# A change to a kernel

A Trainium2 kernel in Tile. Each change is traced through the code before it is run; then its result is given, and at the end why.

## The inputs

From the reference program:

~~~python
D_MODEL = 1024
BATCH = 1
SEQ = 4096
DEPTH = 1
D_MIX = D_MODEL
NORM_EPS = 1e-6
GLA_HEADS = 4
GLA_DK = 64
GLA_DV = 128
GLA_KW = GLA_HEADS * GLA_DK
GLA_VW = GLA_HEADS * GLA_DV
GLA_GATE_RANK = 16
GLA_TAU = 16.0
GLA_CHUNK = 64
RWKV_HEAD = 64
RWKV_W = D_MIX - GLA_VW
RWKV_HEADS = RWKV_W // RWKV_HEAD
RWKV_DECAY_RANK = 64
RWKV_A_RANK = 64
RWKV_GN_EPS = 64e-5
GLA_SPLITS = (GLA_KW, GLA_KW, GLA_VW, GLA_GATE_RANK, GLA_VW)
RWKV_SHIFT_SPLITS = (RWKV_W, RWKV_W, RWKV_W, RWKV_DECAY_RANK, RWKV_A_RANK)
GLA_IN = sum(GLA_SPLITS)
RWKV_SHIFT_W = sum(RWKV_SHIFT_SPLITS)
RWKV_IN = RWKV_SHIFT_W + RWKV_W
IN_WIDTH = GLA_IN + RWKV_IN
kernel_name = "hymba_gla_rwkv7_hybrid"
_drawn_inputs = setup_inputs
def setup_inputs(seed: int = 0) -> dict:
    key = jax.random.key(seed)
    ks = jax.random.split(key, 20)
    n = jax.random.normal
    L = DEPTH
    return {
        "x": n(ks[0], (BATCH, SEQ, D_MODEL), jnp.float32),
        "norm_w": 1.0 + 0.05 * n(ks[1], (L, D_MODEL), jnp.float32),
        "w_in": n(ks[2], (L, D_MODEL, IN_WIDTH), jnp.float32) * D_MODEL ** -0.5,
        "gla_gate_up": n(ks[3], (L, GLA_GATE_RANK, GLA_KW), jnp.float32) * GLA_GATE_RANK ** -0.5,
        "gla_gate_bias": 0.1 * n(ks[4], (L, GLA_KW), jnp.float32),
        "gla_norm_w": 1.0 + 0.05 * n(ks[5], (L, GLA_DV), jnp.float32),
        "rwkv_mu": jax.random.uniform(ks[6], (L, RWKV_SHIFT_W), jnp.float32),
        "rwkv_w0": jax.random.uniform(ks[7], (L, RWKV_W), jnp.float32, -6.0, -1.0),
        "rwkv_w_up": 0.1 * n(ks[8], (L, RWKV_DECAY_RANK, RWKV_W), jnp.float32),
        "rwkv_a0": 0.1 * n(ks[9], (L, RWKV_W), jnp.float32),
        "rwkv_a_up": 0.1 * n(ks[10], (L, RWKV_A_RANK, RWKV_W), jnp.float32),
        "rwkv_k_k": 0.85 + 0.05 * n(ks[11], (L, RWKV_W), jnp.float32),
        "rwkv_k_a": 1.0 + 0.05 * n(ks[12], (L, RWKV_W), jnp.float32),
        "rwkv_r_k": 0.1 * n(ks[13], (L, RWKV_HEADS, RWKV_HEAD), jnp.float32),
        "rwkv_ln_w": 1.0 + 0.05 * n(ks[14], (L, RWKV_W), jnp.float32),
        "rwkv_ln_b": 0.02 * n(ks[15], (L, RWKV_W), jnp.float32),
        "w_out": n(ks[16], (L, D_MIX, D_MODEL), jnp.float32) * D_MIX ** -0.5,
        "final_norm_w": 1.0 + 0.05 * n(ks[17], (D_MODEL,), jnp.float32),
    }
def setup_inputs(seed=0):
    import zlib
    import numpy as np
    out = dict(_drawn_inputs(seed))
    spreads = {}
    factors = {'gla_gate_bias': 3.511,
     'gla_norm_w': 2.685,
     'rwkv_w_up': 4.182,
     'rwkv_a0': 4.006,
     'rwkv_k_k': 3.057,
     'rwkv_k_a': 2.926,
     'rwkv_ln_w': 3.357,
     'rwkv_ln_b': 7.878}
    for name, (base, spread) in spreads.items():
        noise = np.random.default_rng([zlib.crc32(name.encode()), seed]).standard_normal(out[name].shape)
        drawn = base * np.exp(spread * noise) if base else spread * noise
        out[name] = __import__('jax').numpy.asarray(drawn.astype(out[name].dtype))
    for name, factor in factors.items():
        out[name] = (out[name] * factor).astype(out[name].dtype)
    return out
~~~

## The kernel

This version passes the check below. Parts that the changes do not touch are left out, as marked.

~~~python
import math
from contextlib import ExitStack
import concourse.bass as bass
import concourse.tile as tile
from concourse import bass_isa, mybir
from concourse.masks import make_identity
from concourse._compat import with_exitstack
F32 = mybir.dt.float32
F16 = mybir.dt.float16
I32 = mybir.dt.int32
U8 = mybir.dt.uint8
AF = mybir.ActivationFunctionType
ALU = mybir.AluOpType
AX = mybir.AxisListType
PSUM = bass.MemoryType.PSUM
DRAM = bass.MemoryType.DRAM
P = 128
DM = 1024
KT = 8
TB = 512
C = 64
NW = {"r": 4, "g": 3, "o": 2}
NSA = 1
# ... lines 24 to 31 stand in the diff
NC = TB // C
DECAY = math.exp(-0.5)
W_WA = 0
W_R, W_RK, W_RV, W_RG = 1, 5, 9, 13
W_Q, W_K, W_V, W_GG = 17, 19, 21, 25
NWT = 29
# ... lines 38 to 48 left out
PK_FN = 52
NPK = 60
CK_BONES = 0
CK_GONES = 32
CK_C64 = 64
CK_MC = 128
# ... lines 55 to 61 stand in the diff
    nc.scalar.preload_act_table_set("exp_and_others")
    NT = out.shape[1]
    NB = NT // TB
    one = ctx.enter_context(tc.tile_pool(name="one", bufs=1))
    wp = ctx.enter_context(tc.tile_pool(name="wp", bufs=1))
    big = ctx.enter_context(tc.tile_pool(name="big", bufs=1))
    un = ctx.enter_context(tc.tile_pool(name="un", bufs=1))
    rt = ctx.enter_context(tc.tile_pool(name="rt", bufs=1))
    dr = ctx.enter_context(tc.tile_pool(name="dr", bufs=1, space=DRAM))
    psp = ctx.enter_context(tc.tile_pool(name="psp", bufs=1, space=PSUM))
    TABLES = ("pkt", "scl", "invs", "hinv", "mu_s", "omu_s", "carry", "wosc", "woinv", "gnh")
    now = [0.0]
    streams = []
    ready, used, busy = {}, {}, {}
    def parts(ap):
        if ap.tensor.name.rsplit("_", 1)[0] in TABLES:
            return []
        if ap.space == DRAM:
            return [(ap.tensor.name, 0)]
        a = ap.start_partition()
        return [(ap.tensor.name, h) for h in range(a // 64, (a + ap.shape[0] - 1) // 64 + 1)]
    def place(eng, t, d):
        q = busy.setdefault(eng, [])
        while q and q[0][1] < now[0] - 100:
            q.pop(0)
        i = 0
        for i, (a, e) in enumerate(q):
            if t + d <= a:
                break
            t = max(t, e)
        else:
            i = len(q)
        q.insert(i, (t, t + d))
        return t
# ... lines 96 to 100 left out
            clock[0], clock[1] = w, 0.0
        return 1 if clock[2] else 2
    def account(eng, out, ins, d, lag, cols=0):
        rdy = lambda k: (lambda r: r[0] - 0.1 if r[1] == eng and eng in "VSG" else r[0])(ready.get(k, (0.0, "")))
        t = max([0.0] + [rdy(k) for a in ins for k in parts(a)]
# ... lines 106 to 125 stand in the diff
        psum = any(a.space == PSUM for a in ins)
        if eng == "V":
            fast = len(big) == 1 and not psum and op in ("tensor_scalar", "tensor_copy", "tensor_scalar_mul", "tensor_scalar_max")
            return 0.068 + 0.06 * (few > 0) + n / (1920 if fast else 960)
        if eng == "G":
            return 0.42 if op == "partition_all_reduce" else 0.11 + 0.07 * few + n * (2.13 if len(big) > 1 else 0.95) / 960
        t = table[0]
        if f in (AF.Ln, AF.Exp, AF.Tanh):
            table[0] = int(f == AF.Ln)
        return (0.052 if psum else 0.094) + n / 1200 + 0.09 * (few > 0) + 1.2 * (t != table[0])
    class Engine:
        def __init__(self, name, eng):
            self.name, self.eng = name, eng
        def __getattr__(self, op):
# ... lines 140 to 165 stand in the diff
        for x in what:
            if isinstance(x, tuple):
                r = ring.get((x[0], F32))
                for i in range(x[1] if r else 0):
                    y = r[1][(r[0] + i) % len(r[1])]
                    t = max([t] + [used.get(k, 0.0) for k in parts(y)])
            else:
                t = max([t] + [ready.get(k, (0.0, ""))[0] for k in parts(x)])
        return t + EL
    def spawn(gen, prio):
        streams.append([prio, 0.0, None, gen])
    def run():
        while streams:
            can = [s for s in streams if s[2] is None or s[2]()]
            go = [s for s in can if s[1] <= now[0]]
# ... lines 181 to 187 stand in the diff
                streams.remove(s)
                continue
            s[1], s[2] = (now[0], y) if callable(y) else (y, None)
    V, S, G, T, D = (Engine(n, e) for n, e in (("V", nc.vector), ("S", nc.scalar), ("G", nc.gpsimd), ("T", nc.tensor), ("D", nc.sync)))
    ring = {}
    def sb(pool, shape, dt, tag, bufs=1):
        key = (tag, dt)
        if key not in ring:
            ring[key] = [0, [pool.tile(shape, dt, tag=f"{tag}_{i}", name=f"{tag}_{i}") for i in range(bufs)]]
        r = ring[key]
        t = r[1][r[0] % len(r[1])]
        r[0] += 1
        return t
    def tmp():
        return sb(rt, [P, TB], F32, "xr", NXR)
    f4 = lambda t: t.rearrange("p (c t) -> p c t", c=4)
    f3 = lambda t: t.rearrange("p (c t) -> p c t", c=NC)
    xp = [[sb(big, [P, 2, 2, TB], F16, f"x16_{i}_{k}") for k in range(KT // 2)] for i in range(2)]
    x16 = [[x[k // 2][:, k % 2] for k in range(KT)] for x in xp]
    mfree = {k: [sb(big, [P, TB], F32, f"mg{k}{i}") for i in range(n)] for k, n in NM.items()}
    xfirst = (mfree["g"] + mfree["r"])[:KT]
    wot = lambda: sb(wp, [P, 2, KT, P], F16, "wo", NW["o"])
    for k in range(KT):
        D.dma_start(xfirst[k], xT[P * k:P * k + P, 0:TB])
    pkt = sb(one, [P, NPK], F32, "pkt")
    D.dma_start(pkt, pk)
    mc = sb(one, [P, 4, P], U8, "mc")
    mg = sb(one, [P, 4, P], U8, "mg")
    bones = sb(one, [P, 32], F32, "bones")
    gones = sb(one, [P, 32], F32, "gones")
    c64 = sb(one, [P, 64], F32, "c64")
    smask = sb(one, [P, TB], U8, "smask")
    gmask = sb(one, [P, TB], U8, "gmask")
# ... lines 221 to 226 stand in the diff
    D.dma_start(wuat, wua)
    gupt = sb(one, [P, 256], F32, "gupt")
    G.memset(gupt, 0.0)
    for g in range(4):
        D.dma_start(gupt[32 * g:32 * g + 16, :], gup)
    half_p = sb(one, [P, 12], F32, "half_p")
    V.tensor_scalar_mul(half_p, pkt[:, PK_W0:PK_W0 + 12], 0.5)
    hka = sb(one, [P, 8], F32, "hka")
    V.tensor_scalar_mul(hka[:, 0:4], pkt[:, PK_KA:PK_KA + 4], 0.5)
    V.tensor_scalar(hka[:, 4:8], pkt[:, PK_KA:PK_KA + 4], -0.5, 1.0, ALU.mult, ALU.add)
    omu = sb(one, [P, 13], F32, "omu")
    V.tensor_scalar(omu, pkt[:, PK_MU:PK_MU + 13], -1.0, 1.0, ALU.mult, ALU.add)
    mu_s = sb(one, [P, 13], F32, "mu_s")
# ... lines 240 to 249 left out
    NBUF = 2
# ... lines 251 to 253 left out
    TT = [sb(un, [P, NC, 64], F32, f"TT{i}") for i in range(NBUF)]
# ... lines 255 to 267 left out
    def absmax_scale(src, s_out, i_out, junk=None):
        m = sb(rt, [P, 2], F32, "am", 4)
        if junk is None:
            V.tensor_reduce(m[:, 0:1], src, op=ALU.max, axis=AX.XY if len(src.shape) == 3 else AX.X, apply_absolute_value=True)
        else:
            S.activation(junk, src, AF.Abs, accum_out=m[:, 0:1])
        G.partition_all_reduce(m[:, 1:2], m[:, 0:1], P, bass_isa.ReduceOp.absmax)
        pow2(m[:, 1:2], s_out, i_out)
    raws = [xp[1][i].rearrange("p k a t -> p (k a t)").bitcast(F32).rearrange("p (k t) -> p k t", k=KT) for i in range(4)]
    hls = [wot(), wot()]
    wdr = [dr.tile([2, P, KT, P], F16, tag=f"wdr{i}", name=f"wdr{i}") for i in range(NWT + KT)]
# ... lines 279 to 281 left out
    woinv = sb(one, [P, KT], F32, "woinv")
# ... lines 283 to 285 left out
        S.activation(h, src, AF.Copy, scale=sc)
        V.scalar_tensor_tensor(l, src, sc, h, ALU.mult, ALU.subtract)
    def get_w(i, st="g"):
        if i not in split_done:
            yield lambda: i in split_done
        if st == "o":
            if done["W"] < NWT + KT:
                yield lambda: done["W"] == NWT + KT
            w = wot()
            w = [w[:, 0], w[:, 1]]
        else:
            w = [sb(wp, [P, KT, P], F16, "w" + st, NW[st]) for _ in range(2)]
        for a in range(2):
            D.dma_start(w[a], wdr[i][a])
        return w
    def load_raw(n, i):
        D.dma_start(raws[n % 4], wt[i] if i < NWT else wo[i - NWT])
    def split_w(n, i):
# ... lines 304 to 309 left out
        else:
            iv = invs[:, i:i + 1]
# ... lines 312 to 334 left out
    def newton(src, mul, add, mx, st):
        v = sb(rt, [P, P], F32, "nv" + NEWTON[st])
        y = sb(rt, [P, P], F32, "ny" + st)
        t = sb(rt, [P, P], F32, "nt" + NEWTON[st])
        if mx is not None:
            V.tensor_scalar_max(v, src, mx)
        else:
            V.tensor_scalar(v, src, mul, add, ALU.mult, ALU.add)
        V.tensor_scalar(t.bitcast(I32), v.bitcast(I32), 1, None, ALU.logical_shift_right)
        V.tensor_scalar(y.bitcast(I32), t.bitcast(I32), -1.0, float(0x5F1FFFF9), ALU.mult, ALU.add)
        for a, c in ((-0.703952253, 1.681913948), (-0.5, 1.5000003)):
            V.tensor_tensor(t, y, y, ALU.mult)
            V.scalar_tensor_tensor(t, t, a, v, ALU.mult, ALU.mult)
            V.scalar_tensor_tensor(y, t, c, y, ALU.add, ALU.mult)
        return y
    def stat_mm(ps, ones, src, first=True, last=True):
        for g in range(4):
            T.matmul(ps[32 * g:32 * g + 32, 0:P], lhsT=ones, rhs=src[:, P * g:P * g + P], start=first, stop=last)
    def bcast(rows, heads, o, st):
        d = sb(dr, [heads, 4, P], F32, "bcd" + st, 2)
        if heads == 2:
            D.dma_start(d.rearrange("h g t -> g h t"), rows[0:P:16])
        else:
# ... lines 358 to 365 stand in the diff
        banks.extend(held.pop(st, []))
    def need(st, n=1):
        rel(st)
        while True:
            if len(banks) < n:
                yield lambda: len(banks) >= n
            banks.sort(key=bank_free)
            if len(banks) >= n and bank_free(banks[n - 1]) <= now[0]:
                break
            if len(banks) >= n:
                yield bank_free(banks[n - 1])
        held[st] = [banks.pop(0) for _ in range(n)]
        return held[st] if n > 1 else held[st][0]
    def bank_free(t):
        return max([0.0] + [used.get(k, 0.0) for k in parts(t)])
    def x_block(b):
        acc = sb(rt, [P, TB], F32, "xacc")
        if b == 0:
            ps = yield from need("X")
        for k in range(KT):
            xr = sb(rt, [P, TB], F32, *(("xr", NXR) if b > 0 else (("rk", "rn", "E", "ta", "kf", "r", "v", "cy")[k],)))
            if b > 0:
                D.dma_start(xr, xT[P * k:P * k + P, TB * b:TB * b + TB])
            x = xr if b > 0 else xfirst[k]
            if b == 0:
                S.activation(xr, x, AF.Square)
                stat_mm(ps, gones, xr, k == 0, k == KT - 1)
            elif k == 0:
                S.activation(acc, x, AF.Square)
            else:
                S.activation(xr, x, AF.Square)
                G.tensor_tensor(acc, acc, xr, ALU.add)
        if b > 0:
            yield after(acc)
# ... lines 400 to 408 stand in the diff
                t = sb(rt, [P, TB], F32, "xr", NXR)
                D.dma_start(t, xT[P * k:P * k + P, TB * b:TB * b + TB])
            else:
                t = xfirst[k]
            V.scalar_tensor_tensor(t, t, nwx[:, k:k + 1], rb, ALU.mult, ALU.mult)
# ... lines 414 to 427 stand in the diff
        S.copy(a[:, 0:1], carry[:, j:j + 1])
        S.activation(a[:, 1:TB + 1], ps, AF.Copy, scale=mu_s[:, j:j + 1])
        V.scalar_tensor_tensor(o, ps, omu_s[:, j:j + 1], a[:, 0:TB], ALU.mult, ALU.add)
        rel("r")
        S.copy(carry[:, j:j + 1], a[:, TB:TB + 1])
        return o
    lo, hi = slice(0, 64), slice(64, 128)
    def rwkv_ab(u, p, b, xs, WA):
        de, do, nb, tt = De[u % NBUF], Do[u % NBUF], Nb[u % NBUF], TT[u % NBUF]
        cs_ = slice(P * p, P * p + P)
        tA = lambda tag, n=1: sb(rt, [P, TB], F32, tag, n)
        rk = shift((yield from proj((yield from get_w(W_RK + p, "r")), xs, "r")), 4 + p, tA("rk"))
        rn = tA("rn")
        S.activation(rn, rk, AF.Square, scale=pkt[:, PK_KK + p:PK_KK + p + 1])
        pz = yield from need("r")
        T.matmul(pz, lhsT=wuat[0:64, cs_], rhs=WA[0:64, :], start=True, stop=True)
        E = tA("E")
        S.activation(E, pz, AF.Tanh, scale=0.5, bias=half_p[:, p:p + 1])
# ... lines 446 to 450 left out
        S.activation(E, E, AF.Exp, scale=DECAY)
        EM = f3(E)
        PC = sb(rt, [P, NC, 1], F32, "PC", 3)
        V.tensor_copy(PC, EP[:, :, C:C + 1])
        pa = yield from need("r")
        T.matmul(pa, lhsT=wuat[64:128, cs_], rhs=WA[64:128, :], start=True, stop=True)
        ta = tA("ta")
        S.activation(ta, pa, AF.Tanh, scale=0.5, bias=half_p[:, 4 + p:5 + p])
        kf = tA("kf")
        G.tensor_scalar(kf, ta, hka[:, p:p + 1], hka[:, 4 + p:5 + p], ALU.mult, ALU.add)
        V.tensor_tensor(kf, kf, rk, ALU.mult)
        rel("r")
        yield after(rn)
        pst = yield from need("r")
        stat_mm(pst, bones, rn)
        bcast(newton(pst[:, 0:P], None, None, 1e-24, "a"), 2, rn, "a")
        V.scalar_tensor_tensor(rn, rk, pkt[:, PK_KK + p:PK_KK + p + 1], rn, ALU.mult, ALU.mult)
# ... lines 468 to 474 stand in the diff
            V.tensor_tensor(bk[q_, :, ok], f3(kf)[q_], EM[q_], ALU.mult)
        V.scalar_tensor_tensor(r, r, pkt[:, PK_RK + p:PK_RK + p + 1], kf, ALU.mult, ALU.mult)
        for q_, d_ in ((lo, de), (hi, do)):
            V.tensor_tensor(d_[q_, :, 0:64], f3(rn)[q_], EP[q_, :, 0:C], ALU.mult)
        for q_, ob, ok in ((lo, lo, hi), (hi, hi, lo)):
            V.scalar_tensor_tensor(bk[q_, :, ob], f3(ta)[q_], -0.5, EM[q_], ALU.mult, ALU.mult)
        v = shift((yield from proj((yield from get_w(W_RV + p, "r")), xs, "r")), 8 + p, tA("v"))
        yield after(r)
        pst = yield from need("r")
# ... lines 484 to 489 stand in the diff
        rel("r")
        yield after(bk, de, do)
        for c0 in range(0, NC, 4):
            pe, po = yield from need("r", 2)
            pe, po = f4(pe), f4(po)
            for i in range(4):
                T.matmul(pe[:, i, :], lhsT=bk[0:64, c0 + i, :], rhs=de[0:64, c0 + i, :], start=True, stop=True)
                T.matmul(po[:, i, :], lhsT=bk[64:128, c0 + i, :], rhs=do[64:128, c0 + i, :], start=True, stop=True)
            cc = slice(c0, c0 + 4)
            V.copy_predicated(nb[0:64, cc, :], mc[0:64], pe[0:64])
            V.copy_predicated(nb[64:128, cc, :], mc[64:128], po[64:128])
            V.copy_predicated(de[64:128, cc, :], mc[64:128], pe[64:128])
            V.copy_predicated(do[0:64, cc, :], mc[0:64], po[0:64])
# ... lines 503 to 514 left out
        E = V if u == 4 * NB - 1 else G
# ... lines 516 to 534 left out
        sv = sb(un, [P, NC, 2, 64], F32, "sv", 2)
        pv = (yield from need("r")).rearrange("p (c t) -> p c t", c=NC)
        for c in range(NC):
            t_ = slice(C * c, C * c + C)
            T.matmul(pv[64:128, c, :], lhsT=v[0:64, t_], rhs=c64[0:64, :], start=True, stop=True)
            T.matmul(pv[0:64, c, :], lhsT=v[64:128, t_], rhs=c64[64:128, :], start=True, stop=True)
        S.copy(sv[64:128, :, 0, :], pv[64:128])
        S.copy(sv[0:64, :, 1, :], pv[0:64])
        i = W_RG + p
        pg = yield from proj((yield from get_w(i, "r")), xs, "r")
        tg = tA("rgs", 2)
        S.activation(tg, pg, AF.Tanh, scale=hinv[:, i:i + 1])
        V.scalar_tensor_tensor(tg, tg, 1.0, pg, ALU.add, ALU.mult)
# ... lines 548 to 562 stand in the diff
                         start=True, stop=True)
        for q0 in (0, 64):
            V.tensor_copy(Vs[q0 + 32:q0 + 64], pl[q0 + 32:q0 + 64, 0])
        yield after(Vs)
        for c in range(NC):
            for q0 in (0, 64):
                T.matmul(pl[q0:q0 + 32, 1, c, :], lhsT=Vs[q0 + 32:q0 + 64, c, :], rhs=tt[q0 + 32:q0 + 64, c, 32:64],
# ... lines 570 to 575 stand in the diff
        S.copy(sv[0:64, 0, 0, :], st[0:64])
        V.tensor_copy(sv[64:128, 0, 1, :], st[64:128])
        dd = ((lo, de, 0), (hi, do, 1))
        for c in range(NC):
            pc = pbank("ch").rearrange("p (a t) -> p a t", a=8)
            for q_, d_, e in dd:
                T.matmul(pc[q_, 0, :], lhsT=d_[:, c, 0:64], rhs=sv[:, c, e, :], start=True, stop=True)
            us = sb(rt, [P, 64], F32, "us", 2)
            S.copy(us, pc[:, 0, :])
            for q_, d_, e in dd:
                T.matmul(py[q_, c, :], lhsT=sv[:, c, e, :], rhs=d_[:, c, 64:128], start=True, stop=False)
            psd = sb(rt, [P, 64], F32, "psd", 2)
            for q_, d_, e in dd:
                S.activation(psd[q_], sv[q_, c, e, :], AF.Copy, scale=PC[q_, c])
            yield after(us) + XL
            for q_, d_, e in dd:
                T.matmul(pc[q_, 1, :], lhsT=tt[q_, c, :], rhs=us[q_], start=True, stop=True)
            S.copy(sv[lo, c, 0, :], pc[lo, 1, :])
            S.copy(sv[hi, c, 1, :], pc[hi, 1, :])
            yield after(sv) + XL
            for q_, d_, e in dd:
                T.matmul(pc[q_, 2, :], lhsT=bkt[:, c, q_], rhs=sv[:, c, e, :], start=True, stop=True)
            for q_, d_, e in dd:
                T.matmul(py[q_, c, :], lhsT=sv[q_, c, e, :], rhs=nb[q_, c, 64:128], start=False, stop=True)
# ... lines 600 to 615 stand in the diff
        yield lambda: len(mfree["r"]) > 0
        mgt[4 + p] = mfree["r"].pop(0)
        V.tensor_tensor(mgt[4 + p], y, tg, ALU.mult)
        absmax(mgt, 4 + p, y)
        done["C"] += 1
    def gla_lr(xs):
        yield after(wgs, xs[KT - 1])
        pr = yield from need("G")
        for n, (a, c) in enumerate(((0, 0), (0, 1), (1, 0))):
            for k in range(2):
                for g in range(4):
                    T.matmul(pr[32 * g:32 * g + 32, :], lhsT=wgs[:, a, 2 * g + k, :], rhs=xs[2 * g + k][:, c, :],
# ... lines 628 to 630 left out
        S.activation(glr, pr, AF.Copy, scale=invs[:, NWT:NWT + 1])
# ... lines 632 to 634 left out
    def gla_proj(j, b, xs):
        n = 2 * b + j
        tG = lambda tag, n=1: sb(rt, [P, TB], F32, tag, n)
        g = gla[n] = {}
        i = W_K + j
        pkk = yield from proj((yield from get_w(i)), xs)
        yield lambda: done["GE"] > n
        ki = g["ki"] = f4(tG("ki"))
        V.scalar_tensor_tensor(ki, f4(pkk), invs[:, i:i + 1], g["bc"], ALU.mult, ALU.mult)
        i = W_Q + j
        pq = yield from proj((yield from get_w(i)), xs)
        qi = g["qi"] = f4(tG("qi"))
        V.scalar_tensor_tensor(qi, f4(pq), invs[:, i:i + 1], g["ep"], ALU.mult, ALU.mult)
        vt = g["vt"] = sb(un, [P, 4, 2 * P], F32, "vt", 1)
# ... lines 649 to 663 stand in the diff
        for e in range(2):
            i = W_GG + 2 * j + e
            pg = yield from proj((yield from get_w(i)), xs)
            yield lambda: done["GH"] >= 2 * n + e - 1
            tg = g[e] = tG("gg", 2)
            S.activation(tg, pg, AF.Tanh, scale=hinv[:, i:i + 1])
            V.scalar_tensor_tensor(tg, tg, 1.0, pg, ALU.add, ALU.mult)
            rel("g")
            done["GG"] += 1
    def gla_pair(j, b, mgt, glr):
        n = 2 * b + j
        tG = lambda tag, n=1: sb(rt, [P, TB], F32, tag, n)
# ... lines 676 to 678 left out
        T.matmul(pz, lhsT=gupt[:, P * j:P * j + P], rhs=glr, start=True, stop=True)
        bc, ep = tG("gbc"), tG("gep")
        V.tensor_scalar(bc, pz, gb, 0.0, ALU.add, ALU.min)
        S.activation(ep, pz, AF.Abs, bias=gb)
        S.activation(ep, ep, AF.Exp, scale=-1.0)
        S.activation(ep, ep, AF.Ln, bias=1.0)
# ... lines 685 to 704 left out
        kt, sm = bc, ep
# ... lines 706 to 713 left out
        for c in range(4):
            for e in range(2):
                q_ = slice(64 * e, 64 * e + 64)
# ... lines 717 to 724 left out
        S.activation(gs, t, AF.Copy, scale=nm[:, 3, 3:4])
        for e in range(2):
            h = 2 * j + e
            q_ = slice(64 * e, 64 * e + 64)
# ... lines 729 to 741 left out
            o, rs = tG("go", 2), tG("grs")
# ... lines 743 to 746 left out
            pst = yield from need("G")
# ... lines 748 to 758 left out
        S.activation(junk, mgt[k], AF.Abs, accum_out=mgt[KT][:, k:k + 1])
    def out_block(b, mgt):
        am = sb(rt, [P, 4], F32, "oam", 2)
        absmax_scale(mgt[KT], am[:, 0:1], am[:, 1:2])
        mh = x16[b % 2]
        for k in range(KT):
            S.activation(mh[k][:, 0, :], mgt[k], AF.Copy, scale=am[:, 0:1])
            V.scalar_tensor_tensor(mh[k][:, 1, :], mgt[k], am[:, 0:1], mh[k][:, 0, :], ALU.mult, ALU.subtract)
        acc = sb(rt, [P, TB], F32, "xacc")
        for n in range(KT):
            w = yield from get_w(NWT + n, "o")
            ps = yield from proj(w, mh, "o")
            iv = sb(rt, [P, 1], F32, "iv", 4)
            V.tensor_tensor(iv, am[:, 1:2], woinv[:, n:n + 1], ALU.mult)
            xr = sb(rt, [P, TB], F32, "xr", NXR)
            D.dma_start(xr, xT[P * n:P * n + P, TB * b:TB * b + TB])
            V.scalar_tensor_tensor(mgt[n], ps, iv, xr, ALU.mult, ALU.add)
            rel("o")
            if n == 0:
                S.activation(acc, mgt[n], AF.Square)
            else:
                S.activation(xr, mgt[n], AF.Square)
                G.tensor_tensor(acc, acc, xr, ALU.add)
        yield after(acc)
        pst = yield from need("o")
        stat_mm(pst, gones, acc)
        rs = sb(rt, [P, TB], F32, "xacc")
        bcast(newton(pst[:, 0:P], 1.0 / DM, 1e-6, None, "g"), 1, rs, "g")
        rel("o")
        for n in range(KT):
            V.scalar_tensor_tensor(mgt[n], mgt[n], pkt[:, PK_FN + n:PK_FN + n + 1], rs, ALU.mult, ALU.mult)
# ... lines 790 to 796 stand in the diff
    raw = sb(rt, [P, 1024], F32, "f4", 1).rearrange("p (k t) -> p k t", k=KT)[:, :, 0:16]
    D.dma_start(raw, wg)
    iv = invs[:, NWT:NWT + 1]
    absmax_scale(raw, scl[:, NWT:NWT + 1], iv)
    V.tensor_tensor(iv, iv, nwx[:, 9:10], ALU.mult)
    G.memset(wgs, 0.0)
    split(raw, scl[:, NWT:NWT + 1], wgs[:, 0, :, 0:16], wgs[:, 1, :, 0:16])
    units = {}
    mgts = [[None] * KT + [sb(one, [P, KT], F32, f"mxs{b % 3}")] for b in range(NB)]
    def masks():
        for m_, o_ in ((smask, CK_SM), (gmask, CK_GM)):
            mt = tmp()
            D.dma_start(mt, ck[:, o_:o_ + TB])
            V.tensor_copy(m_, mt)
        mtmp = tmp().rearrange("p (a i) -> p a i", a=4)[:, 0:2]
        D.dma_start(mtmp, ck[:, CK_MC:CK_MC + 256].rearrange("p (m i) -> p m i", m=2))
# ... lines 813 to 815 left out
    def stream_w():
        o = w_order()
        for n in range(4):
            load_raw(n, o[n])
        masks()
        for n, i in enumerate(o):
# ... lines 822 to 828 stand in the diff
            yield from x_block(b)
            done["X"] += 1
    def stream_a():
        for b in range(NB):
            yield lambda: done["X"] > b
            xs = x16[b % 2]
            WA = shift((yield from proj((yield from get_w(W_WA, "r")), xs, "r")), 12, sb(rt, [P, TB], F32, "wa"))
# ... lines 836 to 844 stand in the diff
            yield lambda: done["X"] > b
            for j in range(2):
                yield lambda: done["GH"] >= 4 * b + 2 * j
                yield from gla_proj(j, b, x16[b % 2])
    def stream_g():
        for b in range(NB):
            yield lambda: done["X"] > b
            glr = yield from gla_lr(x16[b % 2])
            for j in range(2):
                yield from gla_pair(j, b, mgts[b], glr)
# ... lines 855 to 867 stand in the diff
    x = np.asarray(d["x"])[0]
    w = f("w_in")
    RW = 1552
    cols = [np.r_[RW + 1536:RW + 1664]]
    for o in (RW, RW + 512, RW + 1024, RW + 1664):
# ... lines 873 to 875 left out
    kp = lambda a: np.ascontiguousarray(a.reshape(KT, P, a.shape[1]).transpose(1, 0, 2))
    wt = np.stack([kp(w[:, c]) for c in cols])
    wg = kp(w[:, 1024:1040])
    wo = np.stack([kp(f("w_out")[:, P * n:P * n + P]) for n in range(KT)])
    wua = np.concatenate([f("rwkv_w_up"), f("rwkv_a_up")], 0)
    col = lambda a: np.asarray(a).reshape(-1, P).T
    mu = f("rwkv_mu")
    pk = np.concatenate([col(mu[:1536]), col(mu[1536:]), col(f("rwkv_w0")), col(f("rwkv_a0")), col(f("rwkv_k_k")),
                         col(f("rwkv_k_a")), col(f("rwkv_r_k")), col(f("rwkv_ln_w")), col(f("rwkv_ln_b")),
                         col(f("gla_gate_bias")), col(f("gla_norm_w")), col(f("norm_w")),
                         col(d["final_norm_w"])], 1)
    i = np.arange(P)
# ... lines 888 to 899 stand in the diff
def kernel(**inputs):
    import numpy as _np
    import concourse.bacc as _bacc
    import concourse.tile as _tile
    from concourse import mybir as _mybir
# ... lines 905 to 907 left out
    for name, a in _layout(inputs).items():
        a = _np.ascontiguousarray(a)
        arrays[f"in_{name}_dram"] = a
        args.append(nc.dram_tensor(f"in_{name}_dram", a.shape, _mybir.dt.from_np(a.dtype), kind="ExternalInput").ap())
    nt = inputs["x"].shape[1]
    args.append(nc.dram_tensor("out_0_dram", (DM, nt), F32, kind="ExternalOutput").ap())
# ... lines 914 to 918 left out
~~~

## The check

Each version is built for the chip and then run in the instruction-level simulator with its race detector on. The run must end, and the outputs must be finite and agree with the reference within bounds. A version can fail by a data race, a semaphore race, a deadlock, NaN or inf, wrong values, a read of memory that it has not written, or a refusal by the build. The simulator fills memory that was never written with NaN and refuses most reads of bytes that still belong to an earlier tile. Tile gives a tile its slot at its first write; tiles of one tag take their slots in the order in which the code first writes them, while other ready work may be reordered; a deadlock over slots is found when the kernel is built.

## Change 1, to the kernel above

~~~diff
--- before.py
+++ after.py
@@ -24,8 +24,14 @@
 NXR = 2
 NEWTON = {"a": "a", "g": "a", "c": "c"}
 NM = {"g": 5, "r": 5}
-STEP = 2
-XL = 0.6
+STEP = 1
+WA_ = 1
+WB_ = 2.0
+DP = 0.05
+DO = 0.6
+SO = 0.3
+DL = 0.3
+XL = 0.1
 EL = 0.0
 PB = {"ch": 1, "y": 1}
 NBK = 6
@@ -55,7 +61,8 @@
 CK_MG = 256
 CK_SM = 384
 CK_GM = 896
-NCK = 1408
+CK_SEL = 1408
+NCK = 1536
 @with_exitstack
 def hymba_kernel(ctx, tc, xT, wt, wg, wo, wua, gup, pk, ck, out):
     nc = tc.nc
@@ -106,20 +113,43 @@
                 + [used.get(k, 0.0) for k in parts(out)]
                 + [rdy(k) for k in parts(out) if eng != "T"])
         if eng == "T":
-            t = max(t, now[0])
+            t0 = t = max(t, now[0])
             d *= tick(t)
             clock[1] += cols
             now[0] = t + d
         else:
             if eng == "D":
-                t = place("H", t, 0.63) + 1.28
+                t0 = place("H", t, 0.63)
+                t = t0 + 1.28
             t = place(eng, t, d)
+            if eng != "D":
+                t0 = t
         for a in ins:
             for k in parts(a):
                 used[k] = max(used.get(k, 0.0), t + d + (0.95 if eng == "D" else 0.1))
         for k in parts(out):
             ready[k] = (t + d + lag, eng)
+        return t0
     table = [0]
+    todo, wkey, rkey = [], {}, {}
+    def whole(ap):
+        if ap.tensor.name.rsplit("_", 1)[0] in TABLES or ap.space == DRAM:
+            return [(ap.tensor.name, 0)]
+        return parts(ap)
+    def put(t0, outs, ins, f):
+        for a in ins + outs:
+            for k in whole(a):
+                t0 = max(t0, wkey.get(k, 0.0))
+        for a in outs:
+            for k in whole(a):
+                t0 = max(t0, rkey.get(k, 0.0))
+        for a in ins:
+            for k in whole(a):
+                rkey[k] = max(rkey.get(k, 0.0), t0)
+        for a in outs:
+            for k in whole(a):
+                wkey[k] = t0
+        todo.append((t0, f))
     def cost(eng, op, ins, n, f):
         big = [a for a in ins if math.prod(a.shape[1:]) > 1 or n == 1]
         few = len(ins) - len(big)
@@ -140,26 +170,28 @@
             f = getattr(self.eng, op)
             def call(*a, **kw):
                 aps = [x for x in list(a) + list(kw.values()) if isinstance(x, bass.AP)]
+                assert aps
                 if aps:
-                    o, ins = aps[0], aps[1:]
+                    o, ins, outs = aps[0], aps[1:], aps[:1]
                     n = max(math.prod(x.shape) // max(x.shape[0], 1) for x in aps)
                     if self.name == "T":
                         r = ins[-1] if op == "matmul" else ins[0]
                         n = math.prod(r.shape) // r.shape[0] if op == "matmul" else r.shape[0]
                         n *= (4 if op == "matmul" else 2) if r.dtype == F32 else 1
                         g = {32: 0.3, 64: 0.75}.get(o.shape[0], 1.0)
-                        account("T", o, ins, g * n / 2400 + 0.0025, 0.25, n * r.shape[0] / 128)
+                        t0 = account("T", o, ins, g * n / 2400 + 0.0025, 0.25, n * r.shape[0] / 128)
                     elif self.name == "D":
                         b = math.prod(o.shape) * (2 if o.dtype == F16 else 4)
-                        account("D", o, ins, max(0.01, b / 3.6e5), 0.95)
+                        t0 = account("D", o, ins, max(0.01, b / 3.6e5), 0.95)
                     else:
                         e = kw.get("accum_out")
                         ins = [x for x in ins if x is not e]
-                        account(self.name, o, ins, cost(self.name, op, ins, n, a[2] if op == "activation" else None), 0.2)
+                        outs = [o] + ([e] if e is not None else [])
+                        t0 = account(self.name, o, ins, cost(self.name, op, ins, n, a[2] if op == "activation" else None), 0.2)
                         if e is not None:
                             for k in parts(e):
                                 ready[k] = (ready[parts(o)[0]][0] + 0.1, self.name)
-                return f(*a, **kw)
+                put(t0, outs, ins, lambda: f(*a, **kw))
             return call
     def after(*what):
         t = 0.0
@@ -181,7 +213,7 @@
             if not go:
                 now[0] = min(s[1] for s in can)
                 continue
-            s = min(go, key=lambda s: s[0])
+            s = min(go, key=lambda s: s[0]() if callable(s[0]) else s[0])
             try:
                 y = next(s[3])
             except StopIteration:
@@ -221,6 +253,8 @@
     D.dma_start(bones, ck[:, CK_BONES:CK_BONES + 32])
     D.dma_start(gones, ck[:, CK_GONES:CK_GONES + 32])
     D.dma_start(c64, ck[:, CK_C64:CK_C64 + 64])
+    sel = sb(one, [P, P], F32, "sel")
+    D.dma_start(sel, ck[:, CK_SEL:CK_SEL + P])
     ident = sb(one, [P, P], F32, "ident")
     make_identity(nc, ident)
     wuat = sb(one, [P, 512], F32, "wuat")
@@ -358,8 +392,17 @@
             D.dma_start(d[0], rows[0:P:32])
         n = P // heads
         D.dma_start(o, d.rearrange("h g t -> h (g t)").unsqueeze(1).broadcast_to((heads, n, TB)))
+    def spread(rows, ps):
+        d = sb(rt, [P, TB], F32, "rk")
+        G.memset(d, 0.0)
+        for g in range(4):
+            q_ = slice(32 * g, 32 * g + 32)
+            S.copy(d[q_, P * g:P * g + P], rows[q_])
+        yield after(d)
+        T.matmul(ps, lhsT=sel, rhs=d, start=True, stop=True)
     def pbank(tag):
         return sb(psp, [P, TB], F32, tag, PB[tag])
+    count = dict.fromkeys("rgo", 0)
     banks = [sb(psp, [P, TB], F32, f"bank{i}") for i in range(NBK)]
     held = {}
     def rel(st):
@@ -400,9 +443,13 @@
             ps = yield from need("X")
             stat_mm(ps, gones, acc)
         y = newton(ps[:, 0:P], 1.0 / DM, 1e-6, None, "g")
-        rel("X")
-        rb = sb(rt, [P, TB], F32, "xacc")
-        bcast(y, 1, rb, "x")
+        if b == 0:
+            rb = yield from need("X")
+            yield from spread(y, rb)
+        else:
+            rel("X")
+            rb = sb(rt, [P, TB], F32, "xacc")
+            bcast(y, 1, rb, "x")
         xs = x16[b % 2]
         for k in range(KT):
             if b > 0:
@@ -414,14 +461,16 @@
             S.copy(xs[k][:, 0, :], t)
             V.tensor_tensor(xs[k][:, 1, :], t, xs[k][:, 0, :], ALU.subtract)
         yield now[0]
-    def proj(w, xs, st="g"):
+        rel("X")
+    def proj(w, xs, st="g", kt=KT):
         yield after(w[0], xs[STEP - 1])
         ps = yield from need(st)
         for n, (a, c) in enumerate(((0, 0), (0, 1), (1, 0))):
-            for k in range(KT):
+            for k in range(kt):
                 if k % STEP == 0 and n + k > 0:
-                    yield after(w[a], xs[k + STEP - 1])
-                T.matmul(ps, lhsT=w[a][:, k, :], rhs=xs[k][:, c, :], start=(n == 0 and k == 0), stop=(n == 2 and k == KT - 1))
+                    yield after(w[a], xs[min(k + STEP, kt) - 1])
+                count[st] += 1
+                T.matmul(ps, lhsT=w[a][:, k, :], rhs=xs[k][:, c, :], start=(n == 0 and k == 0), stop=(n == 2 and k == kt - 1))
         return ps
     def shift(ps, j, o):
         a = sb(rt, [P, TB + 1], F32, "sa", NSA)
@@ -468,7 +517,7 @@
         V.scalar_tensor_tensor(ta, ta, 1.0, rn, ALU.add, ALU.mult)
         r = shift((yield from proj((yield from get_w(W_R + p, "r")), xs, "r")), p, tA("r"))
         bk = sb(un, [P, NC, P], F32, "bk", 2)
-        yield lambda: done["C"] >= u - 1
+        yield lambda: done["CC"] >= u - 1
         for q_, d_ in ((lo, de), (hi, do)):
             V.tensor_tensor(d_[q_, :, 64:128], f3(r)[q_], EP[q_, :, 1:C + 1], ALU.mult)
         for q_, ob, ok in ((lo, lo, hi), (hi, hi, lo)):
@@ -484,6 +533,7 @@
         stat_mm(pst, bones, r)
         brow = sb(rt, [P, P], F32, "brow", 1)
         S.copy(brow, pst[:, 0:P])
+        yield lambda: done["C"] >= u - 1
         bv = tA("bv", 2)
         bcast(brow, 2, bv, "b")
         V.tensor_tensor(bv, bv, v, ALU.mult)
@@ -548,15 +598,14 @@
         rel("r")
         units[u] = (de, do, nb, tt, sv, bk, PC, bv, tg)
         done["A"] += 1
-    def rwkv_c(p, b, mgt, st_):
-        de, do, nb, tt, sv, bkt, PC, bv, tg = st_
+    def rwkv_i(nb, tt):
         Ta = sb(rt, [P, NC, 32], F32, "Ta", 1)
         Vs = sb(rt, [P, NC, 32], F32, "Vs", 1)
         yield after(tt, nb)
         for q0 in (0, 64):
             V.transpose(Ta[q0:q0 + 32], tt[q0:q0 + 32, :, 0:32])
-        yield after(Ta, ("y", 1))
-        pl = pbank("y").rearrange("p (a c t) -> p a c t", a=2, c=NC)
+        yield after(Ta)
+        pl = (yield from need("i")).rearrange("p (a c t) -> p a c t", a=2, c=NC)
         for c in range(NC):
             for q0 in (0, 64):
                 T.matmul(pl[q0 + 32:q0 + 64, 0, c, :], lhsT=nb[q0:q0 + 32, c, 32:64], rhs=Ta[q0:q0 + 32, c, :],
@@ -570,6 +619,9 @@
                          start=True, stop=True)
         for q0 in (0, 64):
             S.copy(tt[q0:q0 + 32, :, 32:64], pl[q0:q0 + 32, 1])
+        rel("i")
+    def rwkv_c(p, b, mgt, st_):
+        de, do, nb, tt, sv, bkt, PC, bv, tg = st_
         yield after(tt, bkt, sv, ("y", 1))
         py = pbank("y").rearrange("p (c t) -> p c t", c=NC)
         st = Sst[p]
@@ -600,16 +652,28 @@
             for q_, d_, e in dd:
                 dst = sv[q_, c + 1, e, :] if c < NC - 1 else st[q_]
                 V.scalar_tensor_tensor(dst, pc[q_, 2, :], PC[q_, c], psd[q_], ALU.mult, ALU.add)
-            yield after(sv, ("ch", 1)) + XL
+            if c < NC - 1:
+                yield after(sv, ("ch", 1)) + XL
+        yield lambda: done["C"] == done["CC"]
         y = sb(rt, [P, TB], F32, "cy")
         rs = sb(rt, [P, TB], F32, "crs")
         S.copy(y, py.rearrange("p c t -> p (c t)"))
         S.activation(rs, y, AF.Square)
-        yield after(rs, ("ch", 1))
-        pst = pbank("ch")
+        done["CC"] += 1
+        spawn(rwkv_d(p, b, mgt, y, rs, bv, tg), 2.5)
+    def rwkv_d(p, b, mgt, y, rs, bv, tg):
+        yield after(rs)
+        pst = yield from need("d")
         stat_mm(pst, bones, rs)
-        bcast(newton(pst[:, 0:P], 1.0 / 64, 64e-5, None, "c"), 2, rs, "c")
+        st = newton(pst[:, 0:P], 1.0 / 64, 64e-5, None, "c")
+        if b == NB - 1 and p == 3:
+            rs = yield from need("d")
+            yield from spread(st, rs)
+        else:
+            rel("d")
+            bcast(st, 2, rs, "c")
         V.tensor_tensor(y, y, rs, ALU.mult)
+        rel("d")
         V.scalar_tensor_tensor(y, y, pkt[:, PK_LW + p:PK_LW + p + 1], bv, ALU.mult, ALU.add)
         i = W_RG + p
         G.tensor_scalar(y, y, pkt[:, PK_LB + p:PK_LB + p + 1], hinv[:, i:i + 1], ALU.add, ALU.mult)
@@ -649,15 +713,16 @@
         for m in range(2):
             i = W_V + 2 * j + m
             w = yield from get_w(i)
-            yield after(w[0], w[1])
+            yield after(w[0])
             ps = f4((yield from need("g")))
             for t in range(4):
                 for m_, (a, c) in enumerate(((0, 0), (0, 1), (1, 0))):
+                    if t + m_ > 0:
+                        yield after(w[a])
                     for k in range(KT):
+                        count["g"] += 0.25
                         T.matmul(ps[:, t, :], lhsT=xs[k][:, c, P * t:P * t + P], rhs=w[a][:, k, :],
                                  start=(m_ == 0 and k == 0), stop=(m_ == 2 and k == KT - 1))
-                    if t < 3 or m_ < 2:
-                        yield now[0]
             S.activation(vt[:, :, P * m:P * m + P], ps, AF.Copy, scale=invs[:, i:i + 1])
         rel("g")
         done["GV"] += 1
@@ -790,7 +855,61 @@
             D.dma_start(out[P * n:P * n + P, TB * b:TB * b + TB], mgt[n])
             mfree["g" if n < 4 else "r"].append(mgt[n])
         yield now[0]
-    done = dict.fromkeys(("A", "C", "G", "GE", "GV", "GG", "GH", "O", "X", "W"), 0)
+    def out_last(b, mgt):
+        am = sb(rt, [P, 6], F32, "oaml")
+        mh = x16[(b + 1) % 2]
+        def halves(ks, a):
+            absmax_scale(mgt[KT][:, ks[0]:ks[-1] + 1], am[:, a:a + 1], am[:, a + 1:a + 2])
+            for k in ks:
+                S.activation(mh[k][:, 0, :], mgt[k], AF.Copy, scale=am[:, a:a + 1])
+                V.scalar_tensor_tensor(mh[k][:, 1, :], mgt[k], am[:, a:a + 1], mh[k][:, 0, :], ALU.mult, ALU.subtract)
+        K0 = KT - 2
+        ws = [xp[b % 2][i].rearrange("p k a t -> p (k a t)").rearrange("p (n a t) -> p n a t", n=KT, a=2) for i in range(2)]
+        halves(range(K0), 0)
+        iv = sb(rt, [P, 3, KT], F32, "ivl")
+        V.tensor_scalar_mul(iv[:, 0], woinv, am[:, 1:2])
+        part = mgt[:K0] + [mfree["g"].pop(0), mfree["r"].pop(0)]
+        for n in range(KT):
+            w = yield from get_w(NWT + n, "o")
+            for i in range(2):
+                D.dma_start(ws[i][:, n], wdr[NWT + n].rearrange("a p k t -> p a k t")[:, :, K0 + i, :])
+            ps = yield from proj(w, mh, "o", K0)
+            xr = sb(rt, [P, TB], F32, "xr", NXR)
+            D.dma_start(xr, xT[P * n:P * n + P, TB * b:TB * b + TB])
+            V.scalar_tensor_tensor(part[n], ps, iv[:, 0, n:n + 1], xr, ALU.mult, ALU.add)
+        rel("o")
+        for i in range(2):
+            k = K0 + i
+            yield lambda: done["C"] >= 4 * b + 3 + i
+            halves([k], 2 + 2 * i)
+            V.tensor_scalar_mul(iv[:, 1 + i], woinv, am[:, 3 + 2 * i:4 + 2 * i])
+            yield after(mh[k])
+            if i == 1:
+                yield after(("ch", 1))
+                pst = pbank("ch")
+            sq = []
+            for n in range(KT + i):
+                if n < KT:
+                    ps = yield from need("o")
+                    for m, (a, c) in enumerate(((0, 0), (0, 1), (1, 0))):
+                        T.matmul(ps, lhsT=ws[i][:, n, a, :], rhs=mh[k][:, c, :], start=m == 0, stop=m == 2)
+                    V.scalar_tensor_tensor(part[n], ps, iv[:, 1 + i, n:n + 1], part[n], ALU.mult, ALU.add)
+                    if i == 1:
+                        xr = sb(rt, [P, TB], F32, "xr", NXR)
+                        S.activation(xr, part[n], AF.Square)
+                        sq.append(xr)
+                if i == 1 and n > 0:
+                    yield after(sq[n - 1])
+                    stat_mm(pst, gones, sq[n - 1], n == 1, n == KT)
+            rel("o")
+        rs = newton(pst[:, 0:P], 1.0 / DM, 1e-6, None, "g")
+        pb = yield from need("o")
+        yield from spread(rs, pb)
+        for n in range(KT):
+            V.scalar_tensor_tensor(part[n], part[n], pkt[:, PK_FN + n:PK_FN + n + 1], pb, ALU.mult, ALU.mult)
+            D.dma_start(out[P * n:P * n + P, TB * b:TB * b + TB], part[n])
+        yield now[0]
+    done = dict.fromkeys(("A", "C", "G", "GE", "GV", "GG", "GH", "I", "CC", "O", "X", "W"), 0)
     absmax_scale(pkt[:, PK_NW:PK_NW + KT], nwx[:, 8:9], nwx[:, 9:10])
     V.tensor_scalar(nwx[:, 0:KT], pkt[:, PK_NW:PK_NW + KT], nwx[:, 8:9], 1.0 / 32, ALU.mult, ALU.mult)
     V.tensor_scalar_mul(nwx[:, 9:10], nwx[:, 9:10], 32.0)
@@ -822,7 +941,7 @@
             split_w(n, i)
             if n + 4 < len(o):
                 load_raw(n + 4, o[n + 4])
-            yield max(after(hls[n % 2]), now[0] + 4)
+            yield max(after(hls[(n + WA_) % 2]), now[0] + WB_)
     def stream_x():
         for b in range(NB):
             yield lambda: done["O"] >= b - 1 and (b == 0 or done["A"] > 4 * b - 4 and done["W"] == NWT + KT)
@@ -836,9 +955,14 @@
             S.activation(WA[0:64, :], WA[0:64, :], AF.Tanh)
             for p in range(4):
                 yield from rwkv_ab(4 * b + p, p, b, xs, WA)
+    def stream_i():
+        for u in range(4 * NB):
+            yield lambda: done["A"] > u
+            yield from rwkv_i(units[u][2], units[u][3])
+            done["I"] += 1
     def stream_c():
         for u in range(4 * NB):
-            yield lambda: done["A"] > u
+            yield lambda: done["I"] > u
             yield from rwkv_c(u % 4, u // 4, mgts[u // 4], units.pop(u))
     def stream_p():
         for b in range(NB):
@@ -855,13 +979,22 @@
             done["G"] += 1
     def stream_o():
         for b in range(NB):
-            yield lambda: done["C"] >= 4 * b + 4 and done["G"] > b and done["X"] >= min(b + 2, NB)
-            yield from out_block(b, mgts[b])
+            if b < NB - 1:
+                yield lambda: done["C"] >= 4 * b + 4 and done["G"] > b and done["X"] >= b + 2
+                yield from out_block(b, mgts[b])
+            else:
+                yield lambda: done["C"] >= 4 * b + 2 and done["G"] > b and done["A"] == 4 * NB
+                yield from out_last(b, mgts[b])
             done["O"] += 1
-    with tc.manual_schedule(engines={mybir.EngineType.PE}):
-        for prio, gen in enumerate((stream_x(), stream_w(), stream_c(), stream_g(), stream_a(), stream_o(), stream_p())):
+    with tc.manual_schedule(engines={getattr(mybir.EngineType, e) for e in ("PE", "DVE", "Activation", "Pool", "SP")}):
+        late = {"r": lambda: 10 + count["r"] / (17 * 24) - DL * (count["r"] >= 17 * 24 * (NB - 1)), "g": lambda: 10 + count["g"] / (12 * 24) + DP,
+                "o": lambda: 10 + count["o"] // (8 * 24) + count["o"] % (8 * 24) / (8 * 24) * SO + DO}
+        for prio, gen in ((0, stream_x()), (1, stream_w()), (2, stream_c()), (3, stream_i()), (4, stream_g()),
+                          (late["r"], stream_a()), (late["o"], stream_o()), (late["g"], stream_p())):
             spawn(gen, prio)
         run()
+        for t0, f in sorted(todo, key=lambda x: x[0]):
+            f()
 def _layout(d):
     import numpy as np
     f = lambda n: np.asarray(d[n])[0]
@@ -888,12 +1021,14 @@
     ck = np.zeros((P, NCK), np.float32)
     ck[:64, CK_BONES] = 1
     ck[64:, CK_BONES + 16] = 1
-    ck[:, CK_GONES] = 1
+    ck[:, CK_GONES:CK_GONES + 32] = 1
     ck[:, CK_C64:CK_C64 + 64] = np.tile(np.eye(64) - 1.0 / 64, (2, 1))
     j, t = i[:, None] % 64, np.arange(64)[None]
     ck[:, CK_MC:CK_MC + 64] = t > j
     ck[:, CK_MC + 64:CK_MC + 128] = t >= j
     ck[:, CK_MG:CK_MG + 128] = i[None] >= i[:, None]
+    ck[i % 32 == 0, CK_SEL:CK_SEL + 64] = 1
+    ck[i % 32 == 16, CK_SEL + 64:CK_SEL + 128] = 1
     ck[:, CK_SM:CK_SM + TB] = np.arange(TB) % C != 0
     ck[:, CK_GM:CK_GM + TB] = np.arange(TB) % P != 0
     return {"xT": x.T, "wt": wt, "wg": wg, "wo": wo, "wua": wua, "gup": f("gla_gate_up"), "pk": pk, "ck": ck}
~~~

### Trace

1. Hunks in order.
- Constants: `STEP` 2→1, `XL` 0.6→0.1, new pacing numbers. `NCK` 1408→1536 with `CK_SEL`.
- `account` returns `t0`. `put` collects every `Engine` call in `todo`.
- `call` defers to `put`. `run` accepts callable priorities.
- New SBUF tile `sel` [128,128] F32. New `spread`, which borrows tag `rk`. New `count`.
- `x_block`: block 0 broadcasts through a PSUM bank. `proj` gains `kt`.
- `rwkv_ab` gates on `CC`, then on `C` before `bv`.
- The inverse moves to `rwkv_i` (bank "i"), the norm tail to `rwkv_d` (bank "d").
- `vt` loop: other yields. `out_last` is new, with tags `oaml`, `ivl` and views of `xp`.
- `stream_w` pace, `stream_i`, `stream_o`, manual schedule on five engines, sorted emission.
- Host: 32 `gones` columns are one, and `sel` is filled.

2. Can the sorted emission swap a dependent pair? `put` raises `t0` to `wkey` for `ins + outs` and to `rkey` for `outs`, which covers RAW, WAW and WAR. Equal times keep append order because `sorted` is stable. Example: `G.memset(d, 0.0)` sets wkey of rk halves 0 and 1 to T; each `S.copy(d[q_...])` gets at least T and stands later; the `sel` matmul gets at least the last copy. Emission therefore respects the generators' order on every key. The lambda captures `f`, `a`, `kw` per call, so nothing is evaluated late.

3. Are the keys wide enough? `whole` leaves no table without a key, so `carry[:, j:j+1]` read and write are ordered. `accum_out` is put into `outs`. The strided read `rows[0:P:16]` has shape[0]=8, so `parts` names only half 0 although partitions reach 112. Its writers are the last `y` write of `newton` and `S.copy(brow, ...)`, each one instruction over both halves, and the next overwrite also names half 0. The narrow key still orders both directions.

4. Views: `raws` and `ws` are rearrangements of `xp` tiles and keep `tensor.name`. Each ring entry is a pool tile made once with its own tag, so reordered first writes cannot contend for a slot. `make_identity(nc, ident)` is emitted directly, ahead of everything; `ident` is then only read in the printed lines. Left-out setup lines cannot be judged here.

5. Engine queues: all five now follow one emission order, which is topological for the dependencies, so a queue cannot wait on something behind it. Accumulating matmuls share bank and half keys, so start flags stay first. The Trainium skill's PSUM page says `first_mm` clears bank × written quadrants; two halves of one bank may swap without harm.

6. `spread` values. `sel` rows with i%32==0 feed columns 0..63, rows i%32==16 feed 64..127. For g=2, `d` columns 256..383 hold only rows 64..95, so outputs are row 64 (m<64) and row 80 (m≥64). With `bones`, columns 0 and 16 give head sums, so rows 64 and 80 are the two heads. With `gones`, row 80 must be the full sum; `ck[:, CK_GONES:CK_GONES + 32] = 1` supplies it. Unused rows carry a finite value, with `bones` rsqrt of eps, times zero. `CK_GM + TB` = 1408, so `sel` overlaps nothing. Shapes are lhsT [128,128], rhs [128,512], output one bank.

7. Is `rk` free at each `spread`? Block 0: `stream_a` waits for `done["X"] > b`, and the square in rk was already consumed by `stat_mm`. Unit 31: its C part needs `A` of all units, so `rwkv_ab` is over. `out_last`: after `done["C"]` ≥ 32. No interleaving remains.

8. Block 0 `rb` is PSUM, used as the only PSUM tensor of `V.scalar_tensor_tensor`, which is legal on VectorE. The bank goes back by `rel("X")` after the loop. Block b>0 calls `rel` twice; `held.pop(st, [])` tolerates it.

9. Buffer lifetimes in the split unit. Unit u reuses `De[u%2]`, `Nb`, `TT`, which `rwkv_c(u-2)` reads. Gate `done["CC"] >= u - 1` opens when units 0..u-2 have emitted their chunk loops. `rwkv_d(u-2)` still needs `bv` and `tg`, both rings of 2, and `yield lambda: done["C"] >= u - 1` precedes `bv`; `tg` comes later still. `PC`, ring 3, is written ungated for u, but finishing A of u-1 required CC ≥ u-2, so unit u-3 is done. For u=0,1 the gates are open at once; u=31 needs 30.

10. Could two `rwkv_d` share `held["d"]`, `cy` or `crs`? `yield lambda: done["C"] == done["CC"]` keeps the next `y` write until the previous tail has added to C. One tail is alive at a time.

11. Inverse: `stream_i` reads `units[u]` after `A > u`; `stream_c` pops after `I > u`. `tt` is finished in emission before `rwkv_c` reads it. `pl` is 2·8·32=512 fp32, one bank, released after the copies.

12. Do banks deadlock? Six serve X, r, g, G, i, d, o. `rwkv_ab` holds one "r" bank while waiting for C, and "g" may wait on GE with one. The tail and `i` need one each and `need` gives back the old one first. With r, g and perhaps G parked, three banks remain for i, d, o.

13. `out_last`, b=7. `mh` = x16[0]: last used by block 6 and `out_block(6)`, both emitted. `ws` = xp[1]: block 7's activations, whose readers are over by `done["A"] == 4*NB` and `G > b`. Per tile 2·2·512=2048=8·2·128, so the view fits; the DMA is [128,2,128] on both sides.

14. `mfree`: g has 5, block 7 holds 4, one is popped. r has 5: four for units 28..31 and one popped. Earlier blocks returned theirs, so neither pop meets an empty list. `part[:6]` reuses `mgt[0..5]` after `halves(range(6))` emitted the reads. `mgt[6]` waits for C≥31, `mgt[7]` for C≥32.

15. Scales: columns am 0/1, 2/3, 4/5 with `iv[:,0..2]`; each partial product is unscaled by its own inverse, so the sum equals the full projection. K split 0..5, 6, 7 with three hi/lo products each: complete. `part[6]`, `part[7]` are written in the first loop before being read.

16. Final statistics: `sq[n-1]` and the new `xr` alternate in a ring of two; n=1 starts, n=8 stops, so eight tiles accumulate. `pst` is `ch`, free once all chunk loops are done. Every output row is stored.

17. Space: `sel` adds 512 B per partition, `oaml` and `ivl` little; the total cannot be formed.

18. Weighing: no fault follows from the printed lines. The riskiest access is the overwrite of `xp[1]` through `ws`, closed by `done["G"] > b and done["A"] == 4 * NB`; next is the deferred emission, closed by `put`'s keys. What remains is unseen setup lines and space. The forecast is a pass.

Verdict before the run: it passes the check (chance of passing: 82 in 100).

### Result

The version passed the check.

## Why change 1 passed

A near version failed with a data race:

~~~text
PsumBankConflict: PSUM bank conflict (core 0): PE WRITE(bank1_0_179) and the earlier PE WRITE(bank1_0_179) both use PSUM bank 1, partitions 0-31, and nothing orders them: the earlier instruction is PE instruction #33 and engine PE is only synchronized with PE instructions through #32. PSUM collision: two Tensor Engine matmuls from different row tiles (stationary operands at SBUF partitions 0 and 32, tiling mode 32x128) write the same PSUM bank quadrant (partitions 0-127 and 0-127) without ordering. The PE array runs different row tiles of one tiling mode concurrently; on trn2 this is NRT error 1004 (PSUM_COLLISION) at 4 or more fp32 columns per matmul and silently wrong sums at 1-2 columns.
[cut]
~~~

From that version to this one (the hunks that bear on the fault; 8 others are left out):

~~~diff
--- before.py
+++ after.py
@@ -390,8 +394,14 @@
         D.dma_start(o, d.rearrange("h g t -> h (g t)").unsqueeze(1).broadcast_to((heads, n, TB)))
     def spread(rows, ps):
+        d = sb(rt, [P, TB], F32, "rk")
+        G.memset(d, 0.0)
         for g in range(4):
-            T.matmul(ps[:, P * g:P * g + P], lhsT=sel[32 * g:32 * g + 32, :], rhs=rows[32 * g:32 * g + 32, :], start=True, stop=True)
+            q_ = slice(32 * g, 32 * g + 32)
+            S.copy(d[q_, P * g:P * g + P], rows[q_])
+        yield after(d)
+        T.matmul(ps, lhsT=sel, rhs=d, start=True, stop=True)
     def pbank(tag):
         return sb(psp, [P, TB], F32, tag, PB[tag])
+    count = dict.fromkeys("rgo", 0)
     banks = [sb(psp, [P, TB], F32, f"bank{i}") for i in range(NBK)]
     held = {}
@@ -435,7 +445,6 @@
         y = newton(ps[:, 0:P], 1.0 / DM, 1e-6, None, "g")
         if b == 0:
-            yield after(y)
             rb = yield from need("X")
-            spread(y, rb)
+            yield from spread(y, rb)
         else:
             rel("X")
@@ -657,7 +668,6 @@
         st = newton(pst[:, 0:P], 1.0 / 64, 64e-5, None, "c")
         if b == NB - 1 and p == 3:
-            yield after(st)
             rs = yield from need("d")
-            spread(st, rs)
+            yield from spread(st, rs)
         else:
             rel("d")
@@ -853,40 +864,46 @@
                 S.activation(mh[k][:, 0, :], mgt[k], AF.Copy, scale=am[:, a:a + 1])
                 V.scalar_tensor_tensor(mh[k][:, 1, :], mgt[k], am[:, a:a + 1], mh[k][:, 0, :], ALU.mult, ALU.subtract)
-        w7 = xp[b % 2][0].rearrange("p k a t -> p (k a t)").rearrange("p (n a t) -> p n a t", n=KT, a=2)
-        halves(range(KT - 1), 0)
-        iv = sb(rt, [P, 2, KT], F32, "ivl")
+        K0 = KT - 2
+        ws = [xp[b % 2][i].rearrange("p k a t -> p (k a t)").rearrange("p (n a t) -> p n a t", n=KT, a=2) for i in range(2)]
+        halves(range(K0), 0)
+        iv = sb(rt, [P, 3, KT], F32, "ivl")
         V.tensor_scalar_mul(iv[:, 0], woinv, am[:, 1:2])
-        yield lambda: len(mfree["g"]) > 0
-        part = mgt[:KT - 1] + [mfree["g"].pop(0)]
+        part = mgt[:K0] + [mfree["g"].pop(0), mfree["r"].pop(0)]
         for n in range(KT):
             w = yield from get_w(NWT + n, "o")
-            D.dma_start(w7[:, n], wdr[NWT + n].rearrange("a p k t -> p a k t")[:, :, KT - 1, :])
-            ps = yield from proj(w, mh, "o", KT - 1)
+            for i in range(2):
+                D.dma_start(ws[i][:, n], wdr[NWT + n].rearrange("a p k t -> p a k t")[:, :, K0 + i, :])
+            ps = yield from proj(w, mh, "o", K0)
             xr = sb(rt, [P, TB], F32, "xr", NXR)
             D.dma_start(xr, xT[P * n:P * n + P, TB * b:TB * b + TB])
             V.scalar_tensor_tensor(part[n], ps, iv[:, 0, n:n + 1], xr, ALU.mult, ALU.add)
         rel("o")
-        yield lambda: done["C"] >= 4 * b + 4
-        halves([KT - 1], 2)
-        V.tensor_scalar_mul(iv[:, 1], woinv, am[:, 3:4])
-        yield after(mh[KT - 1], ("ch", 1))
-        pst = pbank("ch")
-        sq = []
-        for n in range(KT + 1):
-            if n < KT:
-                ps = yield from need("o")
-                for m, (a, c) in enumerate(((0, 0), (0, 1), (1, 0))):
-                    T.matmul(ps, lhsT=w7[:, n, a, :], rhs=mh[KT - 1][:, c, :], start=m == 0, stop=m == 2)
-                V.scalar_tensor_tensor(part[n], ps, iv[:, 1, n:n + 1], part[n], ALU.mult, ALU.add)
-                xr = sb(rt, [P, TB], F32, "xr", NXR)
-                S.activation(xr, part[n], AF.Square)
-                sq.append(xr)
-            if n > 0:
-                yield after(sq[n - 1])
-                stat_mm(pst, gones, sq[n - 1], n == 1, n == KT)
+        for i in range(2):
+            k = K0 + i
+            yield lambda: done["C"] >= 4 * b + 3 + i
+            halves([k], 2 + 2 * i)
+            V.tensor_scalar_mul(iv[:, 1 + i], woinv, am[:, 3 + 2 * i:4 + 2 * i])
+            yield after(mh[k])
+            if i == 1:
+                yield after(("ch", 1))
+                pst = pbank("ch")
+            sq = []
+            for n in range(KT + i):
+                if n < KT:
+                    ps = yield from need("o")
+                    for m, (a, c) in enumerate(((0, 0), (0, 1), (1, 0))):
+                        T.matmul(ps, lhsT=ws[i][:, n, a, :], rhs=mh[k][:, c, :], start=m == 0, stop=m == 2)
+                    V.scalar_tensor_tensor(part[n], ps, iv[:, 1 + i, n:n + 1], part[n], ALU.mult, ALU.add)
+                    if i == 1:
+                        xr = sb(rt, [P, TB], F32, "xr", NXR)
+                        S.activation(xr, part[n], AF.Square)
+                        sq.append(xr)
+                if i == 1 and n > 0:
+                    yield after(sq[n - 1])
+                    stat_mm(pst, gones, sq[n - 1], n == 1, n == KT)
+            rel("o")
         rs = newton(pst[:, 0:P], 1.0 / DM, 1e-6, None, "g")
-        yield after(rs)
         pb = yield from need("o")
-        spread(rs, pb)
+        yield from spread(rs, pb)
         for n in range(KT):
             V.scalar_tensor_tensor(part[n], part[n], pkt[:, PK_FN + n:PK_FN + n + 1], pb, ALU.mult, ALU.mult)
@@ -1002,5 +1022,5 @@
     ck[:64, CK_BONES] = 1
     ck[64:, CK_BONES + 16] = 1
-    ck[:, CK_GONES] = 1
+    ck[:, CK_GONES:CK_GONES + 32] = 1
     ck[:, CK_C64:CK_C64 + 64] = np.tile(np.eye(64) - 1.0 / 64, (2, 1))
     j, t = i[:, None] % 64, np.arange(64)[None]
~~~

The likeliest place to break was `spread`, which copies four groups of statistic rows over one PSUM bank. The passing version makes `d` block-diagonal (`G.memset(d, 0.0)`, then four `S.copy(d[q_, P * g:P * g + P], rows[q_])`). It then issues one full-height `T.matmul(ps, lhsT=sel, rhs=d, start=True, stop=True)`. All 128 stationary rows form one row tile, so no second row tile writes that bank.

The near version issued four matmuls with `lhsT=sel[32 * g:32 * g + 32, :]` into `ps[:, P * g:P * g + P]`. These had row tiles 0, 32, 64 and 96, disjoint columns, one bank and all 128 output partitions. The message names stationary partitions 0 and 32, mode 32x128. The pair is likely g=0 and g=1 in block 0: eight `stat_mm` calls of four matmuls give 32, so the earlier write, #33, would be the first `spread` matmul.

The rule stands both in the message and in the Trainium skill's PSUM page: different row tiles of one tiling mode must not write one bank quadrant unordered. Column disjointness and TensorE queue order do not help.

`ck[:, CK_GONES:CK_GONES + 32] = 1` closes a second fault. With one column set, rows such as 80 would hold a zero sum and `sel` would copy the wrong factor to outputs 64..127. That is not run.

On a chip. No chip run of this version is shown, and a pass in the simulator leaves that open.

The trace in hindsight. Step 6 came nearest: it checked that `sel` and the block-diagonal `d` give the right rows, and it found why one `gones` column is not enough. It never asked about row tiles, so the main risk went unnamed, and step 18 called the `xp[1]` overwrite the riskiest access.

Step 4 is false at "`ident` is then only read in the printed lines": after `make_identity(nc, ident)` no printed line uses it.

Step 13's claim that `G > b` ends the block's readers leans partly on left-out lines of `gla_pair`. Step 12's bank count and step 17's space total were not fully worked out. The pass settles, for the simulator's run, the deferred emission order, the banks and the space.

To carry over. When a matmul is split by slices of the contraction partitions, check that different row tiles of one tiling mode never write the same PSUM bank and quadrant unordered, even in disjoint columns; a single matmul over a zero-padded, block-diagonal operand avoids it.
